# A change to a kernel

A Trainium2 kernel in Tile. Each change is traced through the code before it is run; then its result is given, and at the end why.

## The inputs

From the reference program:

~~~python
D_MODEL = 1024
BATCH = 1
SEQ = 256
DEPTH = 2
N_MIXERS = 2
N_A_LAYERS = (DEPTH + 1) // 2
N_B_LAYERS = DEPTH // 2
EPS = 1e-6
D_FF = ((8 * D_MODEL // 3 + 127) // 128) * 128
A_DK = 128
A_DV = 128
A_HEADS = D_MODEL // A_DK
A_CONV = 4
A_CHUNK = 64
B_HD = 64
B_HEADS = D_MODEL // B_HD
B_KV_HEADS = 4
B_WINDOW = 128
B_BLOCK = 128
DEPTH_2 = 1
N_META = 16
CHUNK = 128
META_PAD = (-N_META) % CHUNK
RET_HEADS = 8
RET_DK = 64
RET_DV = 128
RET_QK_W = RET_HEADS * RET_DK
RET_V_W = RET_HEADS * RET_DV
MLA_HEADS = 8
MLA_Q_RANK = 384
MLA_KV_RANK = 256
MLA_NOPE = 64
MLA_ROPE = 32
MLA_DV = 64
MLA_QK = MLA_NOPE + MLA_ROPE
D_FF_2 = ((-(-8 * D_MODEL // 3) + 255) // 256) * 256
ROPE_BASE = 10000.0
RMS_EPS = 1e-6
GN_EPS = 1e-5
SPLIT_SIZES = (RET_QK_W, RET_QK_W, RET_V_W, RET_V_W, MLA_Q_RANK, MLA_KV_RANK, MLA_ROPE, D_MODEL, D_MODEL)
SPLIT_IDX = tuple(int(s) for s in np.cumsum(SPLIT_SIZES)[:-1])
D_IN = int(sum(SPLIT_SIZES))
_drawn_inputs = setup_inputs
def setup_inputs(seed=0):
    out = dict(first_inputs(seed))
    for name, value in second_inputs(seed + 1).items():
        if name != "x":
            out[name + "_2"] = value
    return out
def setup_inputs(seed=0):
    import zlib
    import numpy as np
    out = dict(_drawn_inputs(seed))
    spreads = {}
    factors = {'ffn1_norm': 3.349,
     'ffn2_norm': 4.405,
     'a_out_norm': 4.481,
     'b_sinks': 2.785,
     'norm_mix_w_2': 3.897,
     'ret_gn_w_2': 8.0,
     'mla_q_norm_w_2': 8.0,
     'mla_kv_norm_w_2': 8.0,
     'norm_ffn_w_2': 13.318,
     'b_b_in': 4.777,
     'b_b_out': 4.677}
    for name, (base, spread) in spreads.items():
        noise = np.random.default_rng([zlib.crc32(name.encode()), seed]).standard_normal(out[name].shape)
        drawn = base * np.exp(spread * noise) if base else spread * noise
        out[name] = __import__('jax').numpy.asarray(drawn.astype(out[name].dtype))
    for name, factor in factors.items():
        out[name] = (out[name] * factor).astype(out[name].dtype)
    return out
~~~

## The kernel

This version passes the check below. Parts that the changes do not touch are left out, as marked.

~~~python
from contextlib import ExitStack, contextmanager
import numpy as np
import concourse.bass as bass
import concourse.tile as tile
from concourse import mybir
from concourse._compat import with_exitstack
F32 = mybir.dt.float32
F32R = mybir.dt.float32r
I32 = mybir.dt.int32
AF = mybir.ActivationFunctionType
ALU = mybir.AluOpType
AX = mybir.AxisListType
PSUM = bass.MemoryType.PSUM
P = 128
D = 1024
KD = 8
S = 256
NM = 16
ST = S + NM
FF = 2816
KF = 22
H = 8
EPS = 1e-6
GN_EPS = 1e-5
BIG = 1e30
LINE = 512
LEAD = 64
CP_FILL = 320
SP_FILL = 448
GDN_PLAN = (
    "g0 g1 d2 d0 d1 d3 q0 k0 q1 z0 k1 x0 z1 q2 k2 z2 n0 G0 z3 x1 q3 k3 q4 n1 e1 G1 k4 z4 q5 i0 z5 k5 q6 "
    "v0 n2 e0 v1 G2 k6 q7 k7 z6 w0 e3 n3 G3 L1 v2 R1 i1 L0 z7 M1 R0 S1 M0 N1 S0 v3 T1 N0 v4 T0 w1 A0 A1 "
    "v5 B0 B1 v6 C1 C0 D0 E0 D1 L3 y0 E1 R3 L2 w2 e2 t0 R2 v7 y1 M3 M2 t1 S3 N3 w3 S2 T3 N2 A3 B3 T2 A2 "
    "C3 B2 D3 E3 y3 C2 D2 E2 t3 y2 t2 o0 o1"
)
SWA_PLAN = (
    "p0 p1 p2 p3 p4 p5 p6 p7 p8 v0 s3 s0 s1 s2 p9 pa t0 t3 t1 pb w0 s5 w1 t2 s4 w2 w3 s6 s7 t4 t5 t6 w4 "
    "w5 t7 w6 w7 o0 o1"
)
MLA_PLAN = (
    "y0 s1 s0 y1 s6 t0 s2 t1 w0 t2 s3 y2 s4 y3 t3 w1 t4 s5 y4 s7 t5 y5 w2 t6 y6 t7 y7 w3"
)
_COLS = {}
def _col_layout():
    off = 0
    for name, n in (
        ("ffn1_norm0", 8), ("ffn1_norm1", 8), ("mix_norm0", 8), ("mix_norm1", 8),
        ("ffn2_norm0", 8), ("ffn2_norm1", 8), ("final_norm", 8), ("a_out_norm", 1),
        ("conv", 96), ("b_b_in", 12), ("b_b_out", 8), ("norm_mix_2", 8), ("ret_gn", 8),
        ("mla_q_norm", 3), ("mla_kv_norm", 2), ("norm_ffn_2", 8), ("norm_final_2", 8),
    ):
        _COLS[name] = (off, n)
        off += n
    return off
NCOL = _col_layout()
_TABS = {}
TAB_W = 0
for _n, _w in (
    ("ident", 128), ("tri", 128), ("low", 128), ("blk", 128), ("rot", 128),
    ("lvl", 128), ("lvlT", 128), ("cosT", ST), ("sinT", ST),
    ("rel", 3 * S), ("swa", 256), ("swa0", 128), ("cosn", 48), ("sinn", 48),
# ... lines 62 to 64 left out
def _tables():
    t = np.zeros((P, TAB_W), np.float32)
    def put(name, a):
        o, w = _TABS[name]
        t[: a.shape[0], o : o + w] = a.reshape(a.shape[0], w)
# ... lines 70 to 85 left out
    def ang(dim):
        half = dim // 2
        inv = base ** (-np.arange(half, dtype=np.float32) / np.float32(half))
        return pos[:, None] * inv[None, :].astype(np.float32)
    ar = ang(64)
    put("cosT", np.tile(np.cos(ar).T, (4, 1)).astype(np.float32))
    put("sinT", np.tile(np.sin(ar).T, (4, 1)).astype(np.float32))
# ... lines 93 to 106 left out
def _tiles(w, cols):
    k = w.shape[0] // P
    return [np.ascontiguousarray(w[:, c].reshape(k, P, -1).transpose(1, 0, 2)).reshape(P, -1) for c in cols]
def _cat(parts):
    return np.ascontiguousarray(np.concatenate(parts, axis=1))
def _layout(inp):
    inp = {k: np.asarray(v) for k, v in inp.items()}
    ar = np.arange
    def blk(o, n, w=P):
        return [ar(o + w * j, o + w * j + w) for j in range(n)]
    out = {}
    out["xt"] = np.ascontiguousarray(inp["x"][0].T.reshape(KD, P, S).transpose(1, 0, 2)).reshape(P, -1)
    out["mt"] = np.ascontiguousarray(inp["meta_tokens_2"].T.reshape(KD, P, NM).transpose(1, 0, 2)).reshape(P, -1)
    for f in (1, 2):
        for l in range(2):
            gu = inp[f"ffn{f}_w_gu"][l]
            cols = [c for m in range(KF) for c in (ar(m * P, m * P + P), ar(FF + m * P, FF + m * P + P))]
            out[f"gu{f}{l}"] = _cat(_tiles(gu, cols))
            out[f"dn{f}{l}"] = _cat(_tiles(inp[f"ffn{f}_w_down"][l], blk(0, KD)))
    g, u = inp["w_ffn_gate_2"][0], inp["w_ffn_up_2"][0]
    out["gu30"] = _cat([t for a, b in zip(_tiles(g, blk(0, KF)), _tiles(u, blk(0, KF))) for t in (a, b)])
    out["dn30"] = _cat(_tiles(inp["w_ffn_down_2"][0], blk(0, KD)))
    w = inp["a_w_in"][0]
    out["aqk"] = _cat(_tiles(w, [c for h in range(H) for c in (ar(h * P, h * P + P), ar(D + h * P, D + h * P + P))]))
# ... lines 131 to 133 left out
    wa = inp["a_w_out"][0]
    out["aout"] = _cat(_tiles(wa[:512], blk(0, KD)) + _tiles(wa[512:], blk(0, KD)))
    perm = np.concatenate([ar(((pr * 2 + hf) * 4 + gg) * 64, ((pr * 2 + hf) * 4 + gg) * 64 + 64)
                           for pr in range(2) for gg in range(4) for hf in range(2)])
    bcols = [c for c in blk(D, 4)] + [perm[j * P : j * P + P] for j in range(8)]
    out["bin"] = _cat(_tiles(inp["b_w_in"][0], bcols))
    wb = inp["b_w_out"][0][perm]
    out["bout"] = _cat(_tiles(wb[:512], blk(0, KD)) + _tiles(wb[512:], blk(0, KD)))
    w = inp["w_in_2"][0]
    o_rq, o_rk, o_rv, o_rg, o_cq, o_ckv, o_kr, o_gr, o_gm = 0, 512, 1024, 2048, 3072, 3456, 3712, 3744, 4768
# ... lines 144 to 148 left out
    out["wuv"] = _cat(_tiles(inp["w_uv_2"][0], [ar(512)]))
    out["wro"] = _cat(_tiles(inp["w_ret_out_2"][0], blk(0, KD)))
    out["wmo"] = _cat(_tiles(inp["w_mla_out_2"][0], blk(0, KD)))
    out["wo"] = _cat(_tiles(inp["w_o_2"][0], blk(0, KD)))
    cv = np.zeros((P, NCOL), np.float32)
    def put(name, v):
        o, n = _COLS[name]
        cv[:, o : o + n] = v.reshape(n, P).T
# ... lines 157 to 179 left out
def kernel_body(ctx: ExitStack, tc: tile.TileContext, dram: dict, out: bass.AP, dump=None):
    nc = tc.nc
    class Home:
        def __init__(self, lines, rest):
            self.lines, self.rest = lines, rest
    @contextmanager
    def home(name):
        with tc.tile_pool(name=name, bufs=1) as lines, tc.tile_pool(name=name + "r", bufs=1) as rest:
            yield Home(lines, rest)
    def pool(name, bufs=1, **kw):
        return ctx.enter_context(tc.tile_pool(name=name, bufs=bufs, **kw))
    rest = pool("cr")
    rest.tile([P, CP_FILL // 4], F32, tag="fill", name="fill_cp")
    cp = Home(pool("cp"), rest)
    rest = pool("sp", 2)
    rest.tile([P, SP_FILL // 4], F32, tag="fill", name="fill_sp", bufs=1)
# ... lines 196 to 198 left out
    rest.tile([P, (LINE - LEAD) // 4], F32, tag="fill", name="fill_wp")
    ps = ctx.enter_context(tc.tile_pool(name="ps", bufs=3, space=PSUM))
    pm = ctx.enter_context(tc.tile_pool(name="pm", bufs=5, space=PSUM))
    uid = [0]
    def nm(base):
        uid[0] += 1
        return f"{base}_{uid[0]}"
    def sb(at, shape, tag, dt=F32, bufs=None):
        kw = {} if bufs is None else {"bufs": bufs}
        free = int(np.prod(shape[1:]))
        whole = -(-free * 4 // LINE) * LINE // 4
        if not isinstance(at, Home):
            return at.tile(shape, dt, tag=tag, name=nm(tag), **kw)
        if at.lines is None or whole != free and (dt != F32R or free * 4 < LINE):
            return at.rest.tile(shape, dt, tag=tag, name=nm(tag), **kw)
        if whole == free:
            return at.lines.tile(shape, dt, tag=tag, name=nm(tag), **kw)
        assert len(shape) == 2
        return at.lines.tile([shape[0], whole], dt, tag=tag, name=nm(tag), **kw)[:, :free]
    def bank(pool, shape):
        return pool.tile(shape, F32, tag="bank", name=nm("bank"))
    def f32(ap):
        return ap.bitcast(F32)
    mm = nc.tensor.matmul
    V = nc.vector
    A = nc.scalar
    G = nc.gpsimd
    colv = sb(cp, [P, NCOL], "colv")
    XT = sb(cp, [P, KD, ST], "xt")
    X = [XT[:, k, :] for k in range(KD)]
# ... lines 229 to 235 left out
    def load_x(q, k, n):
        q.dma_start(XT[:, k : k + n, :S], dram["xt"][:, k * S : (k + n) * S].rearrange("p (k t) -> p k t", k=n))
    def load_rest():
        nc.sync.dma_start(tabs[:, 128:], dram["tabs"][:, 128:])
        nc.sync.dma_start(rowv, dram["rowv"])
        nc.sync.dma_start(XT[:, :, S:], dram["mt"].rearrange("p (k t) -> p k t", k=KD))
    def tab(name, rows=P):
        o, w = _TABS[name]
        return tabs[:rows, o : o + w]
    def col(name, j):
        o, _ = _COLS[name]
        return colv[:, o + j : o + j + 1]
    def cols(name):
        o, n = _COLS[name]
        return colv[:, o : o + n]
    ident = tab("ident")
    PIECE = 512
    CHUNK = 2048
    class Stream:
        def __init__(self, name, piece=PIECE, sizes=()):
# ... lines 256 to 259 left out
            while sum(sizes) < total:
                sizes.append(min(full, total - sum(sizes)))
            self.loads, self.pieces = [], []
            o = 0
            for n in sizes:
                self.loads.append((o, n))
                for q in range(0, n, piece):
                    self.pieces.append((o + q, min(piece, n - q), len(self.loads) - 1))
                o += n
            self.raw = {}
            self.part = {}
        def load(self, c):
            if c not in self.raw:
                o, n = self.loads[c]
                raw = sb(wp, [P, CHUNK], "raw")
                nc.sync.dma_start(raw[:, :n], self.ap[:, o : o + n])
                self.raw[c] = raw
            return self.raw[c]
        def piece(self, j):
            if j not in self.part:
                off, n, c = self.pieces[j]
                raw = self.load(c)
                o = off - self.loads[c][0]
                hi = sb(wp, [P, PIECE], "whi", F32R, bufs=8)
                lo = sb(wp, [P, PIECE], "wlo", F32R, bufs=8)
                A.copy(hi[:, :n], raw[:, o : o + n])
                V.tensor_tensor(lo[:, :n], raw[:, o : o + n], f32(hi[:, :n]), op=ALU.subtract)
                self.part[j] = (hi, lo)
            return self.part[j]
        def at(self, off, w):
            j = max(i for i, q in enumerate(self.pieces) if q[0] <= off)
            o = off - self.pieces[j][0]
            assert o + w <= self.pieces[j][1]
            hi, lo = self.piece(j)
            return hi[:, o : o + w], lo[:, o : o + w]
    def lin(o, st, off, xs, w=P, n=S, ks=None):
        last = len(xs) - 1
        for k in range(len(xs)) if ks is None else ks:
            xh, xl = xs[k]
            wh, wl = st.at(off + k * w, w)
            mm(o, wh, xh[:, :n], start=k == 0, stop=False)
            mm(o, wl, xh[:, :n], start=False, stop=False)
            mm(o, wh, xl[:, :n], start=False, stop=k == last)
    def split(src, hi, lo):
        A.copy(hi, src)
        V.tensor_tensor(lo, src, f32(hi), op=ALU.subtract)
    def rsq(v, sz):
        G.tensor_tensor(v, v, mhalf[:, :sz], op=ALU.pow)
    class Norm:
        def __init__(self):
            self.xs = []
            self.ssq = None
        def add(self, k, src, w, n=S, square=True):
            xh = sb(cp, [P, ST], f"xh{k}", F32R)
            xl = sb(cp, [P, ST], f"xl{k}", F32R)
            A.activation(xh[:, :n], src[:, :n], AF.Copy, scale=w)
            V.scalar_tensor_tensor(xl[:, :n], src[:, :n], w, f32(xh[:, :n]), op0=ALU.mult, op1=ALU.subtract)
            self.xs.append((xh, xl))
            if square:
                self.ssq = self.accum(self.ssq, src, n)
        def accum(self, acc, src, n):
            if acc is None:
                acc = sb(sp, [P, ST], "ssq")
                A.activation(acc[:, :n], src[:, :n], AF.Square)
                return acc
            q = sb(sp, [P, ST], "sq")
            A.activation(q[:, :n], src[:, :n], AF.Square)
            G.tensor_tensor(acc[:, :n], q[:, :n], acc[:, :n], op=ALU.add)
            return acc
    def ssq_nat(b, ssq, n):
        for c in range((n + P - 1) // P):
            m = min(P, n - c * P)
            mm(b[:m, c : c + 1], ssq[:, c * P : c * P + m], ones[:, 0:1], start=True, stop=True)
    def rnorm_nat(ssq, denom, n=S):
# ... lines 334 to 337 left out
        if n % P:
            V.memset(v, 1.0)
            V.tensor_scalar(v[:, : nt - 1], b[:, : nt - 1], 1.0 / denom, EPS, op0=ALU.mult, op1=ALU.add)
            V.tensor_scalar(v[: n % P, nt - 1 : nt], b[: n % P, nt - 1 : nt], 1.0 / denom, EPS, op0=ALU.mult, op1=ALU.add)
        else:
            V.tensor_scalar(v[:, :nt], b[:, :nt], 1.0 / denom, EPS, op0=ALU.mult, op1=ALU.add)
        rsq(v[:, :nt], nt)
        return v
    def row_bcast(v, n=S, tag="r"):
        b = bank(pm, [P, 512])
        for c in range((n + P - 1) // P):
            m = min(P, n - c * P)
            mm(b[:, c * P : c * P + m], v[:m, c : c + 1].to_broadcast([m, P]), ident[:m, :m], start=True, stop=True)
        r = sb(sp, [P, ST], tag, bufs=2 if tag == "r" else 1)
        V.tensor_copy(r[:, :n], b[:, :n])
        return r
    def opening(norm, jobs, stats=None, n=S, at=(5, 1)):
        a, b, c = ((lambda ks, j=j: lin(*j[0], ks=ks, **j[1])) for j in jobs)
        stats = stats or (lambda: rnorm_nat(norm.ssq, D))
        a(range(KD - 1))
        b(range(at[0]))
        if at[0] < KD - 1:
            rn = stats()
        b(range(at[0], KD - 1))
        a([KD - 1])
        b([KD - 1])
        if at[0] >= KD - 1:
            rn = stats()
        c(range(at[1]))
        r = row_bcast(rn, n)
        c(range(at[1], KD))
        return r
    def ffn(name, norm, after, scale, hook=None, gu=None, first=None):
        with home(nm("ffn")) as fp:
            gu = gu or Stream("gu" + name)
            acts = []
            def proj(i):
                return bank(ps, [P, S]), gu, i * D, norm.xs
            pre = {i: proj(i) for i in range(3)}
            if first:
                first()
            r = opening(norm, [(pre[i], {}) for i in range(3)], at=(KD - 1, 3) if first else (5, 1))
            for m in range(KF):
                for i in (2 * m, 2 * m + 1):
                    if i not in pre:
                        pre[i] = proj(i)
                        lin(*pre[i])
                pg, pu = pre.pop(2 * m)[0], pre.pop(2 * m + 1)[0]
                g = sb(fp, [P, S], "ffg", bufs=2)
                V.tensor_tensor(g, pg, r[:, :S], op=ALU.mult)
                u = sb(fp, [P, S], "ffu", bufs=2)
                V.tensor_tensor(u, pu, r[:, :S], op=ALU.mult)
                A.activation(g, g, AF.Silu)
                V.tensor_tensor(u, g, u, op=ALU.mult)
                ah = sb(fp, [P, S], f"ah{m}", F32R)
                al = sb(fp, [P, S], f"al{m}", F32R)
                split(u, ah, al)
                acts.append((ah, al))
            dn = Stream("dn" + name)
            for d in range(KD):
                pd = bank(ps, [P, S])
                lin(pd, dn, d * FF, acts)
                if hook:
                    hook(d, pd)
                V.scalar_tensor_tensor(X[d][:, :S], pd, scale, X[d][:, :S], op0=ALU.mult, op1=ALU.add)
                after(d)
    def proj_out(st, off, xs, add, after=None):
        n = len(xs)
        pre = [bank(ps, [P, S]) for d in range(2)]
        for ks in (range(n - 1), [n - 1]):
            for d in range(2):
                lin(pre[d], st, off + d * n * P, xs, ks=ks)
        for d in range(KD):
            if d < 2:
                pd = pre[d]
            else:
                pd = bank(ps, [P, S])
                lin(pd, st, off + d * n * P, xs)
            add(d, pd)
            if after:
                after(d)
    def add_x(d, pd):
        V.tensor_tensor(X[d][:, :S], pd, X[d][:, :S], op=ALU.add)
    def deltanet(norm, after):
        with home("gdn") as gp, tc.tile_pool(name="gdr", bufs=1, space=bass.MemoryType.DRAM) as dp:
            z, qk, vs = Stream("az"), Stream("aqk"), Stream("av")
            pre = {}
            ba_ps = bank(pm, [P, 512])
            jobs = [((ba_ps[:16, :S], Stream("aba"), 0, norm.xs), {"w": 16})]
            for i in range(2):
                pre[qk, i] = bank(ps, [P, S])
                jobs.append(((pre[qk, i], qk, i * D, norm.xs), {}))
            r = opening(norm, jobs)
            raw = set(pre)
            def proj(st, i):
                t = pre[st, i] = bank(ps, [P, S])
                lin(t, st, i * D, norm.xs)
                if not scaled:
                    raw.add((st, i))
            scaled = []
            XR = []
            def scale_input(step):
                if step == 0:
                    for j in range(4):
                        t = sb(gp, [P, 2, 2, P], f"kq{4 + j}").rearrange("p a b i -> p a (b i)")
                        for e in range(2):
                            XR.append(t[:, e, :])
                            G.tensor_tensor(XR[-1], X[2 * j + e][:, :S], r[:, :S], op=ALU.mult)
                    return
                for k in range(KD):
                    xh, xl = norm.xs[k]
                    w = col("mix_norm0", k)
                    A.activation(xh[:, :S], XR[k], AF.Copy, scale=w)
                    V.scalar_tensor_tensor(xl[:, :S], XR[k], w, f32(xh[:, :S]), op0=ALU.mult, op1=ALU.subtract)
                scaled.append(True)
            g = sb(gp, [P, 2, 8], "g")
            beta = sb(gp, [P, 2, 8], "beta")
# ... lines 455 to 457 left out
            DN = [sb(gp, [P, 8, P], f"dn{q}") for q in range(2)]
            DT = [sb(gp, [P, 8, P], f"dt{q}") for q in range(2)]
            EB = [sb(gp, [P, 4, P], f"eb{q}") for q in range(2)]
# ... lines 461 to 482 left out
            def sums():
                b = bank(pm, [P, 512])
                gf = g.rearrange("p c h -> p (c h)")
                mm(b[:, 0:16], tab("tri"), gf, start=True, stop=True)
                mm(b[:, 16:32], ones, gf, start=True, stop=True)
                V.tensor_copy(gc, b[:, 0:16].rearrange("p (c h) -> p c h", c=2))
                V.tensor_tensor(kd, b[:, 16:32].rearrange("p (c h) -> p c h", c=2), gc, op=ALU.subtract)
                A.activation(kd, kd, AF.Exp)
                A.activation(eg, gc, AF.Exp)
# ... lines 492 to 508 left out
            ZS = {}
            perm = "p c h -> p h c"
            KQ, VB, KDC, SC, TI, TTI = {}, {}, {}, {}, {}, {}
            nsilu = [0]
            def silu(out, x):
                nsilu[0] += 1
                if nsilu[0] <= 8:
                    A.activation(out, x, AF.Silu, bias=zero)
                else:
                    A.activation(out, x, AF.Silu)
            def source(st, idx):
                b = pre.pop((st, idx))
                if (st, idx) not in raw:
                    return b
                t = sb(gp, [P, S], "pad", bufs=2)
                V.tensor_tensor(t, b, r[:, :S], op=ALU.mult)
                return t
            def conv_tile(st, idx, ch, dst, dst3=False):
                if (st, idx) not in pre:
                    proj(st, idx)
                b = source(st, idx)
                cv = sb(gp, [P, S], "cv", bufs=2)
                A.activation(cv, b, AF.Copy, scale=col("conv", 72 + ch))
                for j in range(3):
                    o = 3 - j
                    V.scalar_tensor_tensor(cv[:, o:], b[:, : S - o], col("conv", 24 * j + ch), cv[:, o:], op0=ALU.mult, op1=ALU.add)
                if dst3:
                    cv = cv.rearrange("p (c i) -> p c i", c=2)
                silu(dst, cv)
            def zed(h):
                proj(z, h)
                zs = sb(gp, [P, S], f"zs{h}")
                silu(zs, source(z, h))
                ZS[h] = zs
            def query(h):
                KQ[h] = sb(gp, [P, 2, 2, P], f"kq{h}")
                conv_tile(qk, 2 * h, h, KQ[h][:, :, 1, :], True)
            def key(h):
                conv_tile(qk, 2 * h + 1, 8 + h, KQ[h][:, :, 0, :], True)
            def norms(p):
                b = bank(pm, [P, 512])
                for hh in range(2):
                    sq = sb(gp, [P, 2, 2, P], "sqkq")
                    A.activation(sq, KQ[2 * p + hh], AF.Square)
                    for c in range(2):
                        for s in range(2):
                            i = hh * 4 + c * 2 + s
                            mm(b[:, i : i + 1], sq[:, c, s, :], ones[:, 0:1], start=True, stop=True)
                rr = sb(gp, [P, 2, 2, 2], "rr", bufs=2)
                rf = rr.rearrange("p a b c -> p (a b c)")
                V.tensor_scalar(rf, b[:, 0:8], EPS, None, op0=ALU.add)
                rsq(rf, 8)
                hs = slice(2 * p, 2 * p + 2)
                b1 = sb(gp, [P, 2, 2], f"b1{p}")
                V.tensor_tensor(b1, beta.rearrange(perm)[:, hs, :], rr[:, :, :, 0], op=ALU.mult)
                ns = sb(gp, [P, 2, 2], f"ns{p}")
                V.scalar_tensor_tensor(ns, b1, -1.0, rr[:, :, :, 0], op0=ALU.mult, op1=ALU.mult)
                e1 = sb(gp, [P, 2, 2], f"e1{p}")
                V.tensor_tensor(e1, ns, eg.rearrange(perm)[:, hs, :], op=ALU.mult)
                oq = sb(gp, [P, 2, 2], f"oq{p}")
                V.tensor_scalar(oq, rr[:, :, :, 1], P ** -0.5, None, op0=ALU.mult)
                oq2 = sb(gp, [P, 2, 2], f"oq2{p}")
                V.tensor_tensor(oq2, oq, oq, op=ALU.mult)
                SC[p] = (b1, e1, oq.rearrange("p a b -> p (a b)"), oq2.rearrange("p a b -> p (a b)"), ns)
            def grams(p):
                q, o = p // 2, 4 * (p % 2)
                ns = SC[p][4]
                for hh in range(2):
# ... lines 577 to 584 left out
                    V.tensor_tensor(DT[q][:, us, :], b[:, :, 1, :], DT[q][:, us, :], op=ALU.mult)
                    q1 = kq[:, 1, 1, :]
                    V.tensor_tensor(q1, q1, EB[q][:, o // 2 + hh, :], op=ALU.mult)
            def early_keys(p):
                kdc = sb(gp, [P, 2, P], f"kdc{p}")
                b = bank(pm, [P, 2, P])
                for hh in range(2):
                    nc.tensor.transpose(b[:, hh, :], KQ[2 * p + hh][:, 0, 0, :], ident)
                for hh in range(2):
                    A.activation(kdc[:, hh, :], b[:, hh, :], AF.Copy, scale=kd[:, 0, 2 * p + hh : 2 * p + hh + 1])
                KDC[p] = kdc
            def invert16(q):
                us = P * P + P
                s1 = dp.tile([8, us], F32, tag=f"s1{q}", name=nm("s1"))
# ... lines 599 to 612 left out
                s2 = dp.tile([2, 64, 256], F32, tag=f"s2{q}", name=nm("s2"))
# ... lines 614 to 626 left out
            VT = {}
            def value(h):
                VT[h] = sb(gp, [P, S], "vt", bufs=3)
                conv_tile(vs, h, 16 + h, VT[h])
            def values(p):
                b = bank(pm, [P, 4, P])
                for hh in range(2):
                    for c in range(2):
                        nc.tensor.transpose(b[:, 2 * hh + c, :], VT[2 * p + hh][:, c * P : c * P + P], ident)
                vb = sb(gp, [P, 4, P], f"vb{p}")
                for u in range(4):
                    A.activation(vb[:, u, :], b[:, u, :], AF.Copy, scale=SC[p][0][:, u // 2, u % 2 : u % 2 + 1])
                VB[p] = vb
            def lvl(name):
                return tab(name).bitcast(I32).unsqueeze(1).to_broadcast([P, 4, P])
            OT, OB = {}, {}
            def unit(d, p):
                return d[p // 2][:, 4 * (p % 2) : 4 * (p % 2) + 4, :]
            ZT = {}
            def left(p, w):
                b = bank(pm, [P, 4, P if w == 16 else w])
                ZT[p] = sb(gp, [P, 4, P if w == 16 else w], "ZT", bufs=3)
                for u in range(4):
                    if w == 16:
                        mm(b[:, u, :], unit(DN, p)[:, u, :], unit(TTI, p)[:, u, :], start=True, stop=True)
                        continue
                    for i, j in low_high(w):
                        mm(b[i, u, :], unit(DN, p)[j, u, i], unit(TTI, p)[j, u, j], start=True, stop=True)
                if w == 16:
                    A.copy(ZT[p], b)
                else:
                    for i, j in low_high(w):
                        A.copy(ZT[p][i, :, :], b[i, :, :])
            def right(p, w):
                z = ZT[p]
                if w == 16:
                    b2, b3 = bank(pm, [P, 4, P]), bank(pm, [P, 4, P])
                    for u in range(4):
                        mm(b2[:, u, :], unit(TI, p)[:, u, :], z[:, u, :], start=True, stop=True)
                    for u in range(4):
                        mm(b3[:, u, :], z[:, u, :], unit(TI, p)[:, u, :], start=True, stop=True)
                    V.copy_predicated(unit(TTI, p), lvl("lvlT"), b2)
                    V.copy_predicated(unit(TI, p), lvl("lvl"), b3)
                    return
                b = bank(pm, [P, 4, w])
                for u in range(4):
                    for i, j in low_high(w):
                        mm(b[i, u, :], unit(TI, p)[i, u, i], z[i, u, :], start=True, stop=True)
                        if 2 * w < P:
                            mm(b[j, u, :], z[i, u, :], unit(TI, p)[i, u, i], start=True, stop=True)
                for i, j in low_high(w):
                    V.tensor_copy(unit(TTI, p)[i, :, j], b[i, :, :])
                    if 2 * w < P:
                        V.tensor_copy(unit(TI, p)[j, :, i], b[j, :, :])
            def low_high(w):
                return [(slice(o, o + w), slice(o + w, o + 2 * w)) for o in range(0, P, 2 * w)]
            def two(p, lhs, rhs):
                b = bank(pm, [P, 2, P])
                for hh in range(2):
                    mm(b[:, hh, :], lhs(hh), rhs(hh), start=True, stop=True)
                return b
            def half(t, c):
                return t.rearrange("p (a c) i -> p a c i", a=2)[:, :, c, :]
            def new0(p):
                b = two(p, lambda hh: unit(TTI, p)[:, 2 * hh, :], lambda hh: VB[p][:, 2 * hh, :])
                A.copy(half(VB[p], 0), b)
            def state(p):
                b = two(p, lambda hh: KDC[p][:, hh, :], lambda hh: VB[p][:, 2 * hh, :])
                A.copy(KDC[p], b)
            def rest(p):
                b = two(p, lambda hh: KQ[2 * p + hh][:, 1, 0, :], lambda hh: KDC[p][:, hh, :])
                for hh in range(2):
                    v1 = VB[p][:, 2 * hh + 1, :]
                    V.scalar_tensor_tensor(v1, b[:, hh, :], SC[p][1][:, hh, 1:2], v1, op0=ALU.mult, op1=ALU.add)
            def new1(p):
                b = two(p, lambda hh: unit(TTI, p)[:, 2 * hh + 1, :], lambda hh: VB[p][:, 2 * hh + 1, :])
                A.copy(half(VB[p], 1), b)
            def read(p):
                AT = unit(DT, p)
                b = bank(pm, [P, 4, P])
                for hh in range(2):
                    mm(b[:, 2 * hh, :], AT[:, 2 * hh, :], VB[p][:, 2 * hh, :], start=True, stop=True)
                    mm(b[:, 2 * hh + 1, :], KQ[2 * p + hh][:, 1, 1, :], KDC[p][:, hh, :], start=True, stop=False)
                    mm(b[:, 2 * hh + 1, :], AT[:, 2 * hh + 1, :], VB[p][:, 2 * hh + 1, :], start=False, stop=True)
                OB[p] = b
            def normed(p):
                b, on = OB[p], unit(DT, p)
                oqf, oq2f = SC[p][2:4]
                ss = sb(gp, [P, 4], "ss", bufs=2)
                for u in range(4):
                    A.activation(on[:, u, :], b[:, u, :], AF.Square, accum_out=ss[:, u : u + 1])
                V.tensor_tensor(ss, ss, oq2f, op=ALU.mult)
                V.tensor_scalar(ss, ss, 1.0 / P, EPS, op0=ALU.mult, op1=ALU.add)
                rsq(ss, 4)
                V.tensor_tensor(ss, ss, oqf, op=ALU.mult)
                V.tensor_tensor(on, b, ss.unsqueeze(2).to_broadcast([P, 4, P]), op=ALU.mult)
            def turned(p):
                on = unit(DT, p)
                b = bank(pm, [P, 4, P])
                for u in range(4):
                    nc.tensor.transpose(b[:, u, :], on[:, u, :], ident)
                ot = sb(gp, [P, 4 * P], f"kq{2 * p}")
                A.activation(ot, b.rearrange("p u i -> p (u i)"), AF.Copy, scale=col("a_out_norm", 0))
                OT[p] = ot
            aout = Stream("aout")
            def out_half(q, after=None):
                OH = sb(gp, [P, 4, S], f"dn{q}", F32R)
                OL = sb(gp, [P, 4, S], f"dt{q}", F32R)
                xs = []
                for j in range(4):
                    h = 4 * q + j
                    zs = ZS[h]
                    V.tensor_tensor(zs, zs, OT[h // 2][:, (h % 2) * S : (h % 2) * S + S], op=ALU.mult)
                    split(zs, OH[:, j, :], OL[:, j, :])
                    xs.append((OH[:, j, :], OL[:, j, :]))
                proj_out(aout, q * 4 * D, xs, add_x, after)
            fn = {"x": scale_input, "g": lambda i: (gates, sums)[i](), "d": decay, "q": query, "k": key, "z": zed, "n": norms, "G": grams, "e": early_keys,
                  "i": invert16, "v": value, "w": values, "L": lambda p: left(p, 16), "R": lambda p: right(p, 16),
                  "M": lambda p: left(p, 32), "S": lambda p: right(p, 32), "N": lambda p: left(p, 64), "T": lambda p: right(p, 64),
                  "A": new0, "B": state, "C": rest, "D": new1, "E": read, "y": normed, "t": turned,
                  "o": lambda q: out_half(q, after if q else None)}
            for w in GDN_PLAN.split():
                fn[w[0]](int(w[1]))
    def window(norm, after):
        with home("swa") as gp:
            st = Stream("bin")
            QKV = {}
            first = [bank(ps, [P, S]) for j in range(3)]
            r = opening(norm, [((first[j], st, j * D, norm.xs), {}) for j in range(3)])
            def proj(j):
                if j < 3:
                    b = first[j]
                else:
                    b = bank(ps, [P, S])
                    lin(b, st, j * D, norm.xs)
                t = sb(gp, [P, S], f"qkv{j}")
                V.tensor_tensor(t, b, r[:, :S], op=ALU.mult)
                V.tensor_scalar(t, t, col("b_b_in", j), None, op0=ALU.add)
                QKV[j] = t
            sc = 64 ** -0.5
            sk8 = sb(gp, [P, 16], "sk8")
            V.tensor_scalar(sk8, rowv[:, 16:32], 1.0 / sc, None, op0=ALU.mult)
            PE = {}
            def scores(pr, blk, hf):
                n, w = 2 * pr + hf, (blk + 1) * P
                rows = slice(hf * 64, hf * 64 + 64)
                pe = sb(gp, [P, 4, w], f"pe{blk}{hf}", bufs=2)
                gb = 2 if blk else 4
                for g in range(0, 4, gb):
                    b = bank(pm, [P, gb, w])
                    for i in range(gb):
                        mm(b[:, i, :], QKV[4 + pr * 4 + g + i][rows, blk * P : blk * P + P], QKV[pr][rows, :w], start=True, stop=True)
                    msk = tab("swa") if blk else tab("swa0")
                    V.tensor_tensor(pe[:, g : g + gb, :], b, msk.unsqueeze(1).to_broadcast([P, gb, w]), op=ALU.add)
                mx = sb(gp, [P, 4], "mx", bufs=4)
# ... lines 782 to 796 left out
            OH = [sb(gp, [P, 4, S], f"oh{q}", F32R) for q in range(2)]
            OL = [sb(gp, [P, 4, S], f"ol{q}", F32R) for q in range(2)]
            PT, OB = {}, {}
            def turn(pr, blk, hf):
                for c in range(blk + 1):
                    b = bank(pm, [P, 4, P])
                    for g in range(4):
                        nc.tensor.transpose(b[:, g, :], PE[pr, blk, hf][:, g, c * P : c * P + P], ident)
                    PT[pr, blk, hf, c] = sb(gp, [P, 4, P], "pt", bufs=4)
                    A.copy(PT[pr, blk, hf, c], b)
            def weigh(pr, blk, hf):
                if not hf:
                    OB[pr, blk] = bank(pm, [P, 4, P])
                ob = OB[pr, blk]
                n = 2 * pr + hf
                for c in range(blk + 1):
                    mm(ob[hf * 64 : hf * 64 + 64, :, :], vn[:, c, n * 64 : n * 64 + 64], PT[pr, blk, hf, c], start=c == 0, stop=c == blk)
                if hf:
                    split(ob, OH[pr][:, :, blk * P : blk * P + P], OL[pr][:, :, blk * P : blk * P + P])
            stw = Stream("bout")
            def add_b(d, pd):
                V.scalar_tensor_tensor(X[d][:, :S], pd, col("b_b_out", d), X[d][:, :S], op0=ALU.add, op1=ALU.add)
            vn = sb(gp, [P, 2, S], "vn")
            def values():
                b = bank(pm, [P, 2, S])
                for c in range(2):
                    for q in range(2):
                        nc.tensor.transpose(b[:, c, q * P : q * P + P], QKV[2 + q][:, c * P : c * P + P], ident)
                V.tensor_copy(vn, b)
            def out(pr):
                xs = [(OH[pr][:, t, :], OL[pr][:, t, :]) for t in range(4)]
                proj_out(stw, pr * 4 * D, xs, add_x if pr else add_b, after if pr else None)
            fn = {"p": proj, "v": lambda i: values(), "s": lambda i: scores(i // 4, i // 2 % 2, i % 2),
                  "t": lambda i: turn(i // 4, i // 2 % 2, i % 2), "w": lambda i: weigh(i // 4, i // 2 % 2, i % 2), "o": out}
            for w in SWA_PLAN.split():
                fn[w[0]](int(w[1], 16))
    class Decay:
        def __init__(self, pool, behind):
            self.pool = pool
            self.nlg = sb(cp, [P, 16], "nlg")
            V.tensor_copy(self.nlg[:, 0:1], behind[:, 0:1])
            A.activation(self.nlg, rowv[:, 32:48], AF.Exp)
            self.lg = sb(cp, [P, 16], "lg")
            V.tensor_scalar(self.lg, self.nlg, -1.0, None, op0=ALU.mult)
            self.t = {}
        def head(self, h, behind):
            rel = sb(self.pool, [P, 3 * S], f"dec{h}")
            V.tensor_copy(rel[:, 0:1], behind[:, 0:1])
            V.tensor_scalar(rel, tab("rel"), self.nlg[:, 8 + h : 9 + h], None, op0=ALU.mult)
            V.scalar_tensor_tensor(rel, tab("rel"), self.lg[:, h : h + 1], rel, op0=ALU.mult, op1=ALU.min)
            A.activation(rel, rel, AF.Exp)
            self.t[h] = rel.rearrange("p (c i) -> p c i", c=3)
    def retention_mla(norm, stats, finish, dec, after):
        xs = norm.xs
        Y = [None] * H
        with home("mx") as gp:
            with home("ret") as rp:
                st = Stream("wret")
                def proj(i):
                    n = S if i % 6 in (1, 4, 5) else ST
                    return bank(ps, [P, n]), st, i * D, xs, n
                pre = {i: proj(i) for i in range(3)}
                r = opening(norm, [(pre[i][:4], {"n": pre[i][4]}) for i in range(3)], stats, ST, at=(6, 5))
                def raw(i, tag):
                    if i not in pre:
                        pre[i] = proj(i)
                        lin(*pre[i][:4], n=pre[i][4])
                    b, n = pre[i][0], pre[i][4]
                    t = sb(rp, [P, ST], tag, bufs=2)[:, :n]
                    V.tensor_tensor(t, b, r[:, :n], op=ALU.mult)
                    return t
# ... lines 868 to 877 left out
                def rope(p, t, i):
                    n = ST if i == 0 else S
                    th, tl = (sb(rp, [P, ST], f"rt{x}", F32R, bufs=2)[:, :n] for x in "hl")
                    split(t, th, tl)
# ... lines 882 to 897 left out
                def val(p, t, hh):
                    b = bank(pm, [P, 3, P])
                    for c in range(2):
                        nc.tensor.transpose(b[:, c, :], t[:, c * P : c * P + P], ident)
                    m = 32 * hh + NM
                    nc.tensor.transpose(b[:m, 2, :], t[:, ST - m : ST], ident)
                    o = sb(rp, [P, 2, P], f"rv{hh}", bufs=2)
                    A.copy(o, b[:, 0:2, :])
                    mv = metav[p % 2][hh]
                    A.copy(mv[m - NM : m, :], b[m - NM : m, 2, :])
                    return o, mv
                def gate(i, hh):
                    t = raw(i, f"rg{hh}")
                    A.activation(t, t, AF.Silu)
                    return t
                def ret(p, k, q):
# ... lines 914 to 916 left out
                    for hh in range(2):
# ... lines 918 to 924 left out
                        pt = sb(rp, [P, 2, S], f"ptr{hh}", bufs=2)
                        d3 = dec.t[2 * p + hh]
                        V.scalar_tensor_tensor(pt, b, 64 ** -0.5, d3[:, 0:2, :], op0=ALU.mult, op1=ALU.mult)
                        pts.append((pt, metap[p % 2][hh]))
                    b = bank(pm, [48, S])
                    mm(b, mh, qh, start=True, stop=False)
# ... lines 931 to 956 left out
                def close(p, yn, rg):
                    b = bank(pm, [P, 4, P])
                    for u in range(4):
                        nc.tensor.transpose(b[:, u, :], yn[:, u, :], ident)
                    for hh in range(2):
                        h = 2 * p + hh
                        V.scalar_tensor_tensor(rg[hh], b[:, 2 * hh : 2 * hh + 2, :].rearrange("p a b -> p (a b)"), col("ret_gn", h), rg[hh], op0=ALU.mult, op1=ALU.mult)
                        y = sb(dec.pool, [P, 3, S], f"dec{h}", F32R)
                        split(rg[hh], y[:, 0, :], y[:, 1, :])
                        Y[h] = y
                pts, vals, gates, yn = {}, {}, {}, {}
                for p in range(4):
# ... lines 969 to 971 left out
                    q = raw(6 * p + 1, "rkraw")
                    v0 = raw(6 * p + 2, "rvraw")
                    k = rope(p, k, 0)
                    if p:
                        close(p - 1, yn[p - 1], gates[p - 1])
                    v1 = raw(6 * p + 3, "rvraw")
                    q = rope(p, q, 1)
                    if not p:
# ... lines 980 to 990 left out
                CK, CQ = Norm(), Norm()
# ... lines 992 to 1009 left out
            with home("mla") as rp:
# ... lines 1011 to 1024 left out
                t2 = sb(rp, [P, 3, 16], "t2")
# ... lines 1026 to 1030 left out
                t2 = sb(rp, [P, 3, 16], "t2")
# ... lines 1032 to 1042 left out
                KFL = [sb(rp, [P, ST], f"kf{h}") for h in range(H)]
# ... lines 1044 to 1056 left out
                VN = sb(rp, [P, 3, 512], "vnat")
# ... lines 1058 to 1073 left out
                QF = sb(rp, [P, H, S], "qf")
# ... lines 1075 to 1104 left out
                def queries_out(i, hf, qn):
                    b = bank(pm, [P, 4, P])
                    for j in range(4):
                        nc.tensor.transpose(b[:, j, :], qn[:, j, :], ident)
                    A.copy(QF[:, 4 * hf : 4 * hf + 4, i * P : i * P + P], b)
# ... lines 1110 to 1118 left out
                MO = []
                PT = {}
# ... lines 1121 to 1137 left out
                def turn(h):
                    pe = PT[h]
                    b, bm = bank(pm, [P, 2, S]), bank(pm, [NM, S])
                    for c in range(3):
                        m = P if c < 2 else NM
                        for i in range(2):
                            o = b[:, c, i * P : i * P + P] if c < 2 else bm[:, i * P : i * P + P]
                            nc.tensor.transpose(o, pe[:, i, c * P : c * P + m], ident)
                    pt = sb(rp, [P, 2, S], "pt", bufs=3)
                    A.copy(pt, b)
                    V.tensor_copy(metap[h % 4][:NM, :], bm)
                    PT[h] = pt[:, 0, :], pt[:, 1, :], metap[h % 4]
                def weigh(pr):
                    b = bank(pm, [P, S])
                    for c in range(3):
                        for hf in range(2):
                            h = 2 * pr + hf
                            mm(b[hf * 64 : hf * 64 + 64, :], VN[:, c, h * 64 : h * 64 + 64], PT[h][c], start=c == 0, stop=c == 2)
                    oh = sb(rp, [P, S], f"oh{pr}", F32R)
                    ol = sb(rp, [P, S], f"ol{pr}", F32R)
                    split(b, oh, ol)
                    MO.append((oh, ol))
                YR = []
                ys = [(y[:, 0, :], y[:, 1, :]) for y in Y]
                def ret_out(d):
                    b = bank(ps, [P, S])
                    lin(b, str_, d * D, ys)
                    t = sb(gp, [P, S], f"ch{d}" if d < 5 else f"cl{d - 5}")
                    A.copy(t, b)
                    YR.append(t)
# ... lines 1168 to 1170 left out
                ME = []
# ... lines 1172 to 1190 left out
    def feed(name):
        cur[0] = Norm()
        new = cur[0]
        def after(d):
            new.add(d, X[d], col(name, d))
        return after
# ... lines 1197 to 1215 left out
    def squares():
        for d in range(KD):
            n.ssq = n.accum(n.ssq, X[d], S)
        V.tensor_copy(tabs[:, P : P + 1], n.ssq[:, 0:1])
        V.tensor_copy(rowv[:, 0:1], n.ssq[:, 0:1])
        V.tensor_copy(X[0][:, S : S + 1], n.ssq[:, 0:1])
        load_rest()
# ... lines 1223 to 1241 left out
    def after_last(d):
        xh = sb(cp, [P, ST], f"xh{d}", F32R)
        xl = sb(cp, [P, ST], f"xl{d}", F32R)
        for sl, w in ((slice(0, S), wfm[:, d : d + 1]), (slice(S, ST), col("norm_mix_2", d))):
            A.activation(xh[:, sl], X[d][:, sl], AF.Copy, scale=w)
            V.scalar_tensor_tensor(xl[:, sl], X[d][:, sl], w, f32(xh[:, sl]), op0=ALU.mult, op1=ALU.subtract)
        mixn.xs.append((xh, xl))
        ssf[0] = mixn.accum(ssf[0], X[d], S)
        V.tensor_scalar(X[d][:, :S], X[d][:, :S], col("final_norm", d), None, op0=ALU.mult)
        mixn.ssq = mixn.accum(mixn.ssq, X[d], ST)
# ... lines 1252 to 1254 left out
    def decays(d, behind):
        if d == 0:
            dec.append(Decay(dpool, behind))
        dec[0].head(d, behind)
    ffn("21", n, after_last, 0.5, decays)
    rms = sb(cp, [P, 8], "rms")
    def mix_rms():
        b = bank(pm, [P, 512])
        ssq_nat(b, ssf[0], S)
        ssq_nat(b[:, 4:], mixn.ssq, ST)
        V.memset(rms, 1.0)
        V.tensor_scalar(rms[:, 4:6], b[:, :2], 1.0 / D, EPS, op0=ALU.mult, op1=ALU.add)
        V.tensor_scalar(rms[:, :2], rms[:, 4:6], EPS, None, op0=ALU.mult)
        V.scalar_tensor_tensor(rms[:, :2], b[:, 4:6], 1.0 / D, rms[:, :2], op0=ALU.mult, op1=ALU.add)
        V.tensor_scalar(rms[:NM, 2:3], b[:NM, 6:7], 1.0 / D, EPS, op0=ALU.mult, op1=ALU.add)
        rsq(rms, 8)
        return rms
    def finish():
        rfb = row_bcast(rms[:, 4:], S, tag="rfb")
        for d in range(KD):
            V.tensor_tensor(X[d][:, :S], X[d][:, :S], rfb[:, :S], op=ALU.mult)
        if dump:
            dump("x4", X[0][:, :S])
# ... lines 1278 to 1283 left out
    def after_fin(d):
        if d < KD - 1:
            fin.ssq = fin.accum(fin.ssq, X[d], S)
        else:
            last.append(fin.accum(None, X[d], S))
        V.tensor_scalar(X[d][:, :S], X[d][:, :S], col("norm_final_2", d), None, op0=ALU.mult)
# ... lines 1290 to 1302 left out
def kernel(**inputs):
    import concourse.bacc as _bacc
    from concourse.bass_utils import run_bass_kernel_spmd as _run
    arrays = _layout(inputs)
    nc = _bacc.Bacc("TRN2", target_bir_lowering=False, num_devices=1)
    dram = {k: nc.dram_tensor(k, a.shape, mybir.dt.from_np(a.dtype), kind="ExternalInput").ap() for k, a in arrays.items()}
    out = nc.dram_tensor("out", (D, S), F32, kind="ExternalOutput").ap()
    with tile.TileContext(nc) as tc:
        kernel_body(tc, dram, out)
    r = _run(nc, [arrays], core_ids=[0])
    return np.ascontiguousarray(r.results[0]["out"].T)[None]
~~~

## The check

Each version is built for the chip and then run in the instruction-level simulator with its race detector on. The run must end, and the outputs must be finite and agree with the reference within bounds. A version can fail by a data race, a semaphore race, a deadlock, NaN or inf, wrong values, a read of memory that it has not written, or a refusal by the build. The simulator fills memory that was never written with NaN and refuses most reads of bytes that still belong to an earlier tile. Tile gives a tile its slot at its first write; tiles of one tag take their slots in the order in which the code first writes them, while other ready work may be reordered; a deadlock over slots is found when the kernel is built.

## Change 1, to the kernel above

~~~diff
--- before.py
+++ after.py
@@ -28,10 +28,10 @@
 CP_FILL = 320
 SP_FILL = 448
 GDN_PLAN = (
-    "g0 g1 d2 d0 d1 d3 q0 k0 q1 z0 k1 x0 z1 q2 k2 z2 n0 G0 z3 x1 q3 k3 q4 n1 e1 G1 k4 z4 q5 i0 z5 k5 q6 "
-    "v0 n2 e0 v1 G2 k6 q7 k7 z6 w0 e3 n3 G3 L1 v2 R1 i1 L0 z7 M1 R0 S1 M0 N1 S0 v3 T1 N0 v4 T0 w1 A0 A1 "
+    "P0 g0 g1 d2 d0 d1 d3 q0 k0 q1 z0 k1 x0 z1 q2 k2 z2 n0 G0 z3 x1 q3 k3 q4 n1 e1 G1 k4 z4 q5 i0 z5 k5 q6 "
+    "v0 n2 e0 v1 G2 k6 q7 k7 z6 w0 e3 n3 G3 i1 L1 v2 R1 L0 z7 M1 R0 S1 M0 N1 S0 v3 T1 N0 v4 T0 w1 A0 A1 "
     "v5 B0 B1 v6 C1 C0 D0 E0 D1 L3 y0 E1 R3 L2 w2 e2 t0 R2 v7 y1 M3 M2 t1 S3 N3 w3 S2 T3 N2 A3 B3 T2 A2 "
-    "C3 B2 D3 E3 y3 C2 D2 E2 t3 y2 t2 o0 o1"
+    "C3 B2 D3 E3 y3 C2 D2 E2 u0 o0 o1 t3 y2 o2 t2 u1 o3 o4 o5 o6 o7"
 )
 SWA_PLAN = (
     "p0 p1 p2 p3 p4 p5 p6 p7 p8 v0 s3 s0 s1 s2 p9 pa t0 t3 t1 pb w0 s5 w1 t2 s4 w2 w3 s6 s7 t4 t5 t6 w4 "
@@ -401,14 +401,16 @@
                     hook(d, pd)
                 V.scalar_tensor_tensor(X[d][:, :S], pd, scale, X[d][:, :S], op0=ALU.mult, op1=ALU.add)
                 after(d)
-    def proj_out(st, off, xs, add, after=None):
+    def proj_out(st, off, xs, add, after=None, ds=range(KD)):
         n = len(xs)
-        pre = [bank(ps, [P, S]) for d in range(2)]
-        for ks in (range(n - 1), [n - 1]):
-            for d in range(2):
-                lin(pre[d], st, off + d * n * P, xs, ks=ks)
-        for d in range(KD):
-            if d < 2:
+        pre = []
+        if ds[0] == 0:
+            pre = [bank(ps, [P, S]) for d in range(2)]
+            for ks in (range(n - 1), [n - 1]):
+                for d in range(2):
+                    lin(pre[d], st, off + d * n * P, xs, ks=ks)
+        for d in ds:
+            if d < len(pre):
                 pd = pre[d]
             else:
                 pd = bank(ps, [P, S])
@@ -536,7 +538,8 @@
                     cv = cv.rearrange("p (c i) -> p c i", c=2)
                 silu(dst, cv)
             def zed(h):
-                proj(z, h)
+                if (z, h) not in pre:
+                    proj(z, h)
                 zs = sb(gp, [P, S], f"zs{h}")
                 silu(zs, source(z, h))
                 ZS[h] = zs
@@ -729,22 +732,25 @@
                 A.activation(ot, b.rearrange("p u i -> p (u i)"), AF.Copy, scale=col("a_out_norm", 0))
                 OT[p] = ot
             aout = Stream("aout")
-            def out_half(q, after=None):
+            OX = {}
+            def out_input(q):
                 OH = sb(gp, [P, 4, S], f"dn{q}", F32R)
                 OL = sb(gp, [P, 4, S], f"dt{q}", F32R)
-                xs = []
+                OX[q] = []
                 for j in range(4):
                     h = 4 * q + j
                     zs = ZS[h]
                     V.tensor_tensor(zs, zs, OT[h // 2][:, (h % 2) * S : (h % 2) * S + S], op=ALU.mult)
                     split(zs, OH[:, j, :], OL[:, j, :])
-                    xs.append((OH[:, j, :], OL[:, j, :]))
-                proj_out(aout, q * 4 * D, xs, add_x, after)
+                    OX[q].append((OH[:, j, :], OL[:, j, :]))
+            def out_part(i):
+                q, d = i // 4, i % 4 * 2
+                proj_out(aout, q * 4 * D, OX[q], add_x, after if q else None, range(d, d + 2))
             fn = {"x": scale_input, "g": lambda i: (gates, sums)[i](), "d": decay, "q": query, "k": key, "z": zed, "n": norms, "G": grams, "e": early_keys,
                   "i": invert16, "v": value, "w": values, "L": lambda p: left(p, 16), "R": lambda p: right(p, 16),
                   "M": lambda p: left(p, 32), "S": lambda p: right(p, 32), "N": lambda p: left(p, 64), "T": lambda p: right(p, 64),
                   "A": new0, "B": state, "C": rest, "D": new1, "E": read, "y": normed, "t": turned,
-                  "o": lambda q: out_half(q, after if q else None)}
+                  "P": lambda h: proj(z, h), "u": out_input, "o": out_part}
             for w in GDN_PLAN.split():
                 fn[w[0]](int(w[1]))
     def window(norm, after):
~~~

### Trace

1. The diff, hunk by hunk.
 - `GDN_PLAN`: `P0` is put in front of `g0`. `i1` moves from after `R1` to before `L1`. The tail `t3 y2 t2 o0 o1` becomes `u0 o0 o1 t3 y2 o2 t2 u1 o3 o4 o5 o6 o7`.
 - `proj_out`: gains `ds`. The two-bank opening runs only if `ds[0] == 0`, and the `d < 2` test becomes `d < len(pre)`. It touches `ps` banks, offsets into `aout`, and `X[d]`.
 - `zed`: calls `proj(z, h)` only if the key is missing from `pre`.
 - `out_half` splits into `out_input(q)` (tags `dn{q}`, `dt{q}`, `zs{h}`, readers of `kq{2p}`) and `out_part(i)`.
 - `fn`: new keys `P` and `u`, and `o` is remapped.

2. Names and dispatch. The letters in use are x g d q k z n G e i v w L R M S N T A B C D E y t o, so `P` and `u` collide with none. `P0` calls `proj(z, 0)`. `z` is the `az` Stream in the enclosing scope; the `z = ZT[p]` inside `right` is local to that function. `scaled` and `raw` both exist before the plan loop runs. Nothing is undefined.

3. Is z0 scaled by `r` exactly once? At `P0`, `scaled` is empty, so `if not scaled: raw.add((st, i))` adds (z,0). The matmul reads `norm.xs` before `x1` rewrites it. At `z0` the key is in `pre`, so no second projection runs. `source` pops the bank, finds (z,0) in `raw`, and multiplies by `r`. For z1 and z2 the key is absent, so `proj` runs as before; z3 precedes `x1` and is raw, and z4 comes after and is not. The factor is applied once in every case. The write in `x1` to `xh[:, :S]` follows the P0 matmuls in program order, so it takes a WAR dependency that Tile tracks.

4. Do the `ps` banks run out? `ps` has bufs=3. `opening` fills (qk,0) and (qk,1), while `ba_ps` is a `pm` bank. `P0` takes the third, so all three are held.
 - Next come `g0 g1 d2 d0 d1 d3`. `sums` uses `bank(pm, ...)`. The bodies of `gates` and `decay` are left out, so whether they use `ps` is not visible.
 - `q0` pops (qk,0): the Vector multiply into `pad` reads it and frees it. `k0` frees (qk,1).
 - `q1` needs (qk,2), the fourth bank, whose slot was freed by q0. It is drained inside the same step.
 - `z0` reads the P0 bank. `k1` takes (qk,3) with at least two slots free.
 The first write of bank four waits for a Vector read that depends only on `r` and on finished matmuls. It does not depend on any later PE instruction. No cycle appears in the printed lines.

5. Does the early z load jam the `raw` slots? `az` for h=0 covers columns 0..1023, which is pieces 0 and 1 of load 0. If loads are 2048 wide, load 0 also serves z1, so its tile lives from P0 to z1. The exact sizes and the `wp` bufs are in omitted lines.
 - Live before the change: at q1, qk load 1 (columns 2048..4095); at z0, z load 0 joins it; at k1 the former ends; at z1 the latter ends. Two are live.
 - Live after the change: z load 0 from P0, then qk load 1 from q1, ending at k1 and z1. The maximum is again two, in swapped order.
 The aba load and qk load 0 have all their pieces split during `opening`, so both are free. Every later step has an unchanged load order until `o`. The peak does not rise. `whi`/`wlo` have 8 slots, and each piece is consumed by the projection that makes it.

6. Moving `i1`. It needs `DN[1]`, which `G2` and `G3` produce; both still come earlier. The steps it passes are `L1`, `v2` and `R1`. L1 and R1 use `unit(..., 1)`, hence q=0 tiles, plus `ZT`. v2 uses `vt` and `cv`. The printed DRAM tiles are tagged `s1{q}` and `s2{q}`, so i1 has its own. The rest of `invert16` is left out. q=0 results had to survive i1 in the old plan as well, since `L0` came after it, and VT[2] lives on to `w1` in both. The consumers of q=1 inverses start at `L3`, well after. No order is broken in what is printed.

7. Does `u0` reuse tags too early? `OH` takes `dn0` and `OL` takes `dt0`.
 - The latest `DN[0]` readers: L/M/N for p=0,1, with the last at `N0`.
 - The latest `DT[0]` users: `E0`, `E1`, `y0`, `y1`, `t0`, `t1`. In the plan all of them precede `A3`.
 - After `u0` come `t3`, `y2` and `t2`; `unit(DT, p)` with p//2 = 1 selects `DT[1]` only.
 `u0` needs OT[0] and OT[1] (t0, t1 done) and ZS[0..3] (done). For `u1`, E3, E2, y3, t3, y2 and t2 all precede it; they are the last users of `DT[1]`. OT[2] and OT[3] exist in tags kq4 and kq6. Both tile sizes are 4096 bytes per partition (8·128·4 and 4·256·4), so there is no growth.

8. `OH` rotates only when each `out_input` is called, and `OX[q]` keeps the views. OX[0] is read by o0..o3, and o3 comes after `u1`. u1 writes `dn1`/`dt1`, which are different tags. OX[0] is therefore intact when o3 reads it. Each ZS is multiplied in place once: heads 0-3 in u0, heads 4-7 in u1.

9. `out_part` by hand.
 - i=0: q=0, d=0, range(0,2), offset 0; pre has two banks, k 0..2 then 3. With `start=k == 0` and `stop=k == last` each group is complete, and the groups sit in different banks.
 - i=2: d=4, range(4,6). `pre` is [], so `4 < 0` is false; a fresh bank is taken with `lin` at 4·512=2048.
 - i=3: d=6, offsets 3072 and 3584.
 - i=4: q=1, d=0, offset 4096 with two pre banks, and `after` on.
 - i=7: d=6,7, offsets 7168 and 7680.
 Every (q, d) pair occurs once, and each 512-wide slice is exactly one piece if pieces are 512-aligned. `after(d)` fires for d=0..7 once and in order, each time after both halves have been added to `X[d]`.

10. Is the aout load split across other work? Columns 2048..4095 load at o2 and finish at o3, with `t2` and `u1` between them. Neither touches a Stream, so no other raw tile queues behind it. The in-step `ps` demand is at most the two pre banks plus rotation.

11. Do the early `add_x` writes disturb anyone? `X[d]` changes from o0 on. Inside deltanet the other printed reader of X is `scale_input(0)` at `x0`, long before. `after` creates new `xh{k}`/`xl{k}` tiles from o4 on; the old ones were last read by the v7 projection. For PSUM collisions, out banks come from `ps`, while `OB` and the transpose banks come from `pm`, so PE writes to the out banks and engine reads of `OB` and the transpose banks sit in different banks. The Trainium skill's PSUM page makes bank × quadrant the unit of collision, and two live tiles share none here.

12. The silu order decides which calls take `bias=zero`. The sequence q0 k0 q1 z0 k1 z1 q2 k2 is unchanged, because `P0` calls no silu.

13. Weighing. No step led to a fault. The riskiest new access is P0 holding the third `ps` bank across the gates and decay steps. `b = source(st, idx)` in q0 releases a bank before q1 asks for one, and `sums` draws from `pm`. The residual risk is the omitted bodies of `gates`, `decay` and `invert16`. The forecast is that the build schedules the kernel and the outputs agree.

Verdict before the run: it passes the check (chance of passing: 88 in 100).

### Result

The version passed the check. It also gave the right result on a Trainium2 chip.

## Why change 1 passed

A near version read memory that it had not written, or went out of bounds:

~~~text
RuntimeError: Attempt to read data for sbuf tensor zero_531_2836 (id: 475) accessed memory that's uninitialized
~~~

From that version to this one:

~~~diff
--- before.py
+++ after.py
@@ -29,5 +29,5 @@
 SP_FILL = 448
 GDN_PLAN = (
-    "z0 g0 g1 d2 d0 d1 d3 q0 k0 q1 k1 x0 z1 q2 k2 z2 n0 G0 z3 x1 q3 k3 q4 n1 e1 G1 k4 z4 q5 i0 z5 k5 q6 "
+    "P0 g0 g1 d2 d0 d1 d3 q0 k0 q1 z0 k1 x0 z1 q2 k2 z2 n0 G0 z3 x1 q3 k3 q4 n1 e1 G1 k4 z4 q5 i0 z5 k5 q6 "
     "v0 n2 e0 v1 G2 k6 q7 k7 z6 w0 e3 n3 G3 i1 L1 v2 R1 L0 z7 M1 R0 S1 M0 N1 S0 v3 T1 N0 v4 T0 w1 A0 A1 "
     "v5 B0 B1 v6 C1 C0 D0 E0 D1 L3 y0 E1 R3 L2 w2 e2 t0 R2 v7 y1 M3 M2 t1 S3 N3 w3 S2 T3 N2 A3 B3 T2 A2 "
@@ -539,5 +539,6 @@
                 silu(dst, cv)
             def zed(h):
-                proj(z, h)
+                if (z, h) not in pre:
+                    proj(z, h)
                 zs = sb(gp, [P, S], f"zs{h}")
                 silu(zs, source(z, h))
@@ -750,5 +751,5 @@
                   "M": lambda p: left(p, 32), "S": lambda p: right(p, 32), "N": lambda p: left(p, 64), "T": lambda p: right(p, 64),
                   "A": new0, "B": state, "C": rest, "D": new1, "E": read, "y": normed, "t": turned,
-                  "u": out_input, "o": out_part}
+                  "P": lambda h: proj(z, h), "u": out_input, "o": out_part}
             for w in GDN_PLAN.split():
                 fn[w[0]](int(w[1]))
~~~

The place where the early z0 could most easily have broken is `silu`. Its first eight calls run `A.activation(out, x, AF.Silu, bias=zero)`, so `zero` must be written before the first of them.

In the near version the plan opens with `z0`. `zed(0)` there projects and then calls `silu` at once, ahead of `g0 g1 d2 d0 d1 d3`. The simulator stopped on `sbuf tensor zero_531_2836`, "accessed memory that's uninitialized". The line that writes `zero` is left out; it likely belongs to one of those six steps.

The passing version separates the two halves. `"P": lambda h: proj(z, h)` runs the matmuls into a `ps` bank, which read weights and `norm.xs`. The activation waits until `z0`, where `if (z, h) not in pre:` skips a second projection. The first silu is again the one in `q0`, after the six steps, as in the kernel before the change.

The deciding rule is in the check and the message: an activation's read of a bias tile that was never written is refused. Code order sets it here, since the read is traced before any write exists.

The other moves hold too: `source` still multiplies by `r`, because (z, 0) entered `raw`, and `out_input` reuses `dn0` and `dt0` after their last readers.

The trace in hindsight. The forecast was right. Step 12 decided the point that the near version got wrong: "`P0` calls no silu", so the eight calls with `bias=zero` stay q0 k0 q1 z0 k1 z1 q2 k2, which a recount confirms. It stopped short of asking who writes `zero`, and step 13 ranked the held `ps` bank as the riskiest access instead.

Steps 4, 5 and 6 leaned on left-out lines: `gates`, `decay`, the stream sizes with the `wp` bufs, and `invert16`. The pass settles that the held bank and the earlier `az` load cause no deadlock over slots, and that `i1` may precede `L1`. The correct chip result agrees.

To carry over. When a plan step is moved to the front of a block, list every operand of its instructions, constant tiles such as an activation's bias included, and check that each is written before the step's new place; moving only the matmul part can avoid the problem.
